# A change to a kernel

A Trainium2 kernel in raw Bass. Each change is traced through the code before it is run; then its result is given, and at the end why.

## The inputs

From the reference program:

~~~python
D_MODEL = 2048
BATCH = 1
SEQ = 256
DEPTH = 1
CHUNK = 64
RET_WIDTH = D_MODEL // 2
RET_HEADS = 8
RET_HEAD_DIM = RET_WIDTH // RET_HEADS
SSM_WIDTH = D_MODEL - RET_WIDTH
SSM_GROUP = 16
SSM_GROUPS = SSM_WIDTH // SSM_GROUP
SSM_STATE = 64
D_FF = -(-8 * D_MODEL // (3 * 256)) * 256
IN_WIDTH = 4 * RET_WIDTH + SSM_WIDTH
ROPE_BASE = 10000.0
EPS = 1e-6
kernel_name = "hybrid_retention_s5_block"
_drawn_inputs = setup_inputs
def setup_inputs(seed: int = 0) -> dict:
    key = jax.random.key(seed)
    ks = jax.random.split(key, 24)
    f32 = jnp.float32
    L = DEPTH
    def nrm(k, shape, scale):
        return jax.random.normal(k, shape, f32) * scale
    def gain(k, shape):
        return 1.0 + 0.02 * jax.random.normal(k, shape, f32)
    n = jnp.arange(SSM_STATE, dtype=f32)
    return {
        "x": nrm(ks[0], (BATCH, SEQ, D_MODEL), 1.0),
        "norm_mix_g": gain(ks[1], (L, D_MODEL)),
        "w_in": nrm(ks[2], (L, D_MODEL, IN_WIDTH), D_MODEL ** -0.5),
        "ret_gn_g": gain(ks[3], (L, RET_WIDTH)),
        "ssm_a_re": -0.5 + 0.01 * nrm(ks[4], (L, SSM_GROUPS, SSM_STATE), 1.0),
        "ssm_a_im": math.pi * n + 0.01 * nrm(ks[5], (L, SSM_GROUPS, SSM_STATE), 1.0),
        "ssm_log_dt": jax.random.uniform(ks[6], (L, SSM_GROUPS), f32, math.log(1e-3), math.log(1e-1)),
        "ssm_b_re": nrm(ks[7], (L, SSM_GROUPS, SSM_STATE, SSM_GROUP), (2 * SSM_GROUP) ** -0.5),
        "ssm_b_im": nrm(ks[8], (L, SSM_GROUPS, SSM_STATE, SSM_GROUP), (2 * SSM_GROUP) ** -0.5),
        "ssm_c_re": nrm(ks[9], (L, SSM_GROUPS, SSM_GROUP, SSM_STATE), (2 * SSM_STATE) ** -0.5),
        "ssm_c_im": nrm(ks[10], (L, SSM_GROUPS, SSM_GROUP, SSM_STATE), (2 * SSM_STATE) ** -0.5),
        "ssm_d": nrm(ks[11], (L, SSM_WIDTH), 1.0),
        "ssm_w_glu": nrm(ks[12], (L, SSM_WIDTH, SSM_WIDTH), SSM_WIDTH ** -0.5),
        "ssm_b_glu": nrm(ks[13], (L, SSM_WIDTH), 0.01),
        "ssm_out_g": gain(ks[14], (L, SSM_WIDTH)),
        "w_out": nrm(ks[15], (L, D_MODEL, D_MODEL), D_MODEL ** -0.5),
        "norm_ffn_g": gain(ks[16], (L, D_MODEL)),
        "w_gate": nrm(ks[17], (L, D_MODEL, D_FF), D_MODEL ** -0.5),
        "w_up": nrm(ks[18], (L, D_MODEL, D_FF), D_MODEL ** -0.5),
        "w_down": nrm(ks[19], (L, D_FF, D_MODEL), D_FF ** -0.5),
        "norm_final_g": gain(ks[20], (D_MODEL,)),
    }
def setup_inputs(seed=0):
    import zlib
    import numpy as np
    out = dict(_drawn_inputs(seed))
    spreads = {}
    factors = {'norm_mix_g': 2.801,
     'ret_gn_g': 54.652,
     'ssm_a_re': 200.0,
     'ssm_b_glu': 45.616,
     'ssm_out_g': 100.96,
     'norm_ffn_g': 18.974,
     'norm_final_g': 23.685,
     'ssm_a_im': 44.008,
     'ssm_log_dt': 45.848,
     'ssm_b_re': 61.48,
     'ssm_b_im': 60.192,
     'ssm_c_re': 60.696,
     'ssm_c_im': 61.384}
    for name, (base, spread) in spreads.items():
        noise = np.random.default_rng([zlib.crc32(name.encode()), seed]).standard_normal(out[name].shape)
        drawn = base * np.exp(spread * noise) if base else spread * noise
        out[name] = __import__('jax').numpy.asarray(drawn.astype(out[name].dtype))
    for name, factor in factors.items():
        out[name] = (out[name] * factor).astype(out[name].dtype)
    return out
~~~

## The kernel

This version passes the check below. Parts that the changes do not touch are left out, as marked.

~~~python
from contextlib import ExitStack
import numpy as np
import concourse.bass as bass
from concourse import mybir
P = 128
D_MODEL = 2048
SEQ = 256
TOK = SEQ // P
CHUNK = 64
HEADS = 8
HEAD_DIM = 128
RET_W = D_MODEL // 2
GROUPS, STATE, CH = 64, 64, 16
D_FF = -(-8 * D_MODEL // (3 * 256)) * 256
IN_W = 5 * RET_W
KB = D_MODEL // P
NCOL = 512
EPS = 1e-6
# ... lines 19 to 22 left out
RAW = 4
SPL = 4
CK = 2 * NCOL
GRP = KB // 2
# ... lines 27 to 34 left out
FG = D_FF // NCOL
# ... lines 36 to 42 left out
V_MIX, V_FFN, V_BGLU, V_OUTG, V_RETG, V_SGN, V_TURN, V_COUNT = 0, 16, 32, 40, 48, 56, 58, 59
# ... lines 44 to 55 left out
U_TR = (12, 19)
WB_AT = (13, 15, 18, 20, 22, 24, 26, 28)
TR_AT = (15, 17, 21, 23, 25, 27, 29, 31)
V_AT = (21, 23, 25, 27, 29, 31, 33, 35)
LAST_V_AT = V_AT[-1] + 2
ANGLE_AT = (23, 27)
TURN_AT = (26, 31)
# ... lines 63 to 76 stand in the diff
HEAD_AT = (61, 62, 65, 66, 75, 76, 78, 79)
STATS_AT = (67, 71, 81, 83)
NORM_AT = (81, 85)
RET_TR = (83, 85)
SG_DUE = 4 + GRP - 1 + 8 * GRP + 5
Y1T_MM = (70, 72, 74, 76)
Y1T_OUT = (74, 76, 78, 80)
Y1T_AT = (79, 84)
GLU_ORDER = ((0, 0), (1, 0), (0, 1), (1, 1), (2, 0), (2, 1), (3, 0), (3, 1))
# ... lines 86 to 99 stand in the diff
        return ctx.enter_context(nc.sbuf_tensor(name, shape, dt))
    def overlay(*layers):
        made, size = {}, 0
        for layer in layers:
            with ExitStack() as scope:
                for name, shape, dt in layer:
                    made[name] = scope.enter_context(nc.sbuf_tensor(name, shape, dt))
                size = max(size, sum(4 * int(np.prod(s[1:])) for _, s, _ in layer))
# ... lines 108 to 111 left out
    with ctx:
        raw = sb("raw", [P, RAW, CK])
        w_hi = sb("w_hi", [P, SPL, CK], F32R)
# ... lines 115 to 117 left out
        m = overlay(
            [("actB_hi", [P, 8, SEQ], F32R), ("actB_lo", [P, 8, SEQ], F32R)],
            [("ffT_hi", [P, 4, SEQ], F32R), ("ffT_lo", [P, 4, SEQ], F32R), ("ff_act", [P, TOK, NCOL], F32)],
        )
        actB_hi, actB_lo, ffT_hi, ffT_lo, ff_act = (m[k] for k in ("actB_hi", "actB_lo", "ffT_hi", "ffT_lo", "ff_act"))
        m = overlay([("x2", [P, TOK, D_MODEL], F32)],
                    [("state", [P, GROUPS, NCH], F32), ("swapped", [P, GROUPS, NCH], F32)],
                    [("below_kT", [P, GROUPS, NCH], F32), ("kT", [P, HEADS, SEQ], F32)],
                    [("warm", [P, NCOL], F32)])
        x2, state, swapped, kT, warm = (m[k] for k in ("x2", "state", "swapped", "kT", "warm"))
# ... lines 128 to 134 left out
        m = overlay(
# ... lines 136 to 139 left out
            [("x_tok", [P, TOK, D_MODEL], F32)],
            [("g_final", [P, D_MODEL], F32)],
# ... lines 142 to 162 left out
        m = overlay(
            [("b_im", [P, GROUPS, CH], F32), ("above_b_im", [P, 2, GROUPS, CH], F32), ("b_re", [P, GROUPS + 1, CH], F32),
             ("c", [P, 2, GROUPS, CH], F32), ("pr", [P, LOC + 1, GROUPS], F32), ("pi", [P, LOC + 1, GROUPS], F32)],
            [("qs", [P, TOK, NCOL], F32), ("qr", [P, TOK, NCOL], F32), ("rot", [P, TOK, NCOL], F32)],
            [("zT", [P, 8, SEQ], F32), ("sqT", [P, 8, SEQ], F32), ("y1T", [P, 8, SEQ], F32)],
            [("x_gain", [P, TOK, D_MODEL], F32)],
        )
        b_im, b_re, c_tab, pr, pi = (m[k] for k in ("b_im", "b_re", "c", "pr", "pi"))
        qs, qr, rot, zT, sqT, y1T, x_gain = (m[k] for k in ("qs", "qr", "rot", "zT", "sqT", "y1T", "x_gain"))
# ... lines 172 to 191 left out
        ss = sb("ss", [P, 5, TOK])
        ss4 = sb("ss4", [P, 2, 4, TOK])
        rstd = sb("rstd", [P, 5, TOK])
# ... lines 195 to 198 left out
        ps = ctx.enter_context(nc.psum_tensor("ps", [P, 8, NCOL], F32))
        R_MIX, R_SSM, R_FFN, R_FIN = range(4)
# ... lines 201 to 206 left out
        d_xtok = [sem(f"d_xtok{i}") for i in range(TOK)]
        d_b, d_c = sem("d_b"), sem("d_c")
        d_swap_back = [sem(f"d_swap_back{i}") for i in range(2)]
        d_dec = [sem(f"d_dec{i}") for i in range(2)]
        d_ktab = [sem(f"d_ktab{i}") for i in range(TBUF)]
        d_kst = [sem(f"d_kst{i}") for i in range(2)]
# ... lines 213 to 219 stand in the diff
            "bn_ready rret_ready ret_ready retT_mm ret_hi ret_lo y_mm y1_ready zero_ready vt_ready vT_mm y1T_mm y1T_ready y1T_hi_ready y1T_lo_ready sig_ready "
            "zT_ready sqT_ready ssm_hi ssm_lo sq_added ssq_mm ssq_ready cols_added last_added h2_mm h2_hi h2_lo x2_sq silu_ready ff_ready "
            "ffT_mm ffT_hi_ready ffT_lo_ready fin_sq gain_done fin_ready fin1_ready last_mm"
        ).split()
        S = {n: sem(n) for n in names}
        block = ctx.enter_context(nc.Block())
        def x_cols(kb):
            first = VEC_COLS + SEQ * kb + (3 * GROUPS if kb >= 2 else 0)
            return slice(first, first + SEQ)
        def in_col(n):
            return IN_COLS[n // GRP]
        def chunk_source(n):
# ... lines 232 to 247 left out
            return w[k * P:(k + 2) * P, c * NCOL:(c + 1) * NCOL].rearrange("(b p) n -> p b n", p=P)
# ... lines 249 to 258 left out
        def s5_group(b):
            return slice(BG * b, BG * (b + 1))
        raw2 = raw[:].rearrange("p s (b n) -> p s b n", b=2)
        raw4 = raw[:].rearrange("p s (b n) -> p s b n", b=4)
        kst_w = kst[:].rearrange("p u h (d c) -> p u h d c", c=CH)
        def state_half(h):
            at = slice(HALF * h, HALF * (h + 1))
# ... lines 266 to 269 left out
        def _(sp):
            def load(n, src, turn=None):
                slot = n % RAW
                if turn is not None:
                    sp.wait_ge(S["low_done"], turn * TURN + (n - RAW + 1))
                elif n >= RAW:
                    sp.wait_ge(S["low_done"], n - RAW + 1)
                glu = turn is None and GLU0 <= n < RET0
# ... lines 278 to 284 left out
            def before(n):
                if n < KB // 2:
                    at = slice((0, PAR_COL)[n] if n < 2 else x_cols(2 * n).start, x_cols(2 * n + 1).stop)
# ... lines 288 to 307 left out
                if n == GLU0 + 9:
                    sp.wait_ge(S["y1T_mm"], 4)
                    sp.wait_ge(S["score_mm"], HEADS)
                    sp.dma_start(x2[:], A["x_tok"]).then_inc(d_xres, 16)
# ... lines 312 to 317 left out
            with sp.Fori(0, FG - 1) as j:
                for c in range(TURN):
                    if c < 2 * GRP:
                        w = A["w_gate"] if c < GRP else A["w_up"]
                        k = 2 * (c % GRP)
                        src = w[k * P:(k + 2) * P, bass.ds((j + 1) * NCOL, NCOL)]
                    else:
                        col, k = divmod(c - 2 * GRP, 2)
                        src = A["w_down"][bass.ds(j * (4 * P) + 2 * k * P, 2 * P), col * NCOL:(col + 1) * NCOL]
                    load(LOOP0 + c, src.rearrange("(b p) n -> p b n", p=P), turn=j)
            for c in range(GRP):
                col, k = divmod(c, 2)
                row = (FG - 1) * 4 * P + 2 * k * P
                load(TAIL0 + c, A["w_down"][row:row + 2 * P, col * NCOL:(col + 1) * NCOL]
                     .rearrange("(b p) n -> p b n", p=P))
            for i, (t, at) in enumerate(OUT_PARTS):
                sp.wait_ge(S["fin_ready"], i + 1)
                sp.dma_start(out[:, t, at], x_gain[:, t, at]).then_inc(d_out, 16)
            sp.wait_ge(d_out, 16 * (len(OUT_PARTS) + 1))
        @block.scalar
        def _(act):
            def high(n, turn=None, at=None):
                if turn is None:
                    act.wait_ge(d_raw[n % RAW], 16 * (n // RAW + 1))
                    if n >= SPL:
                        act.wait_ge(S["pe_done"], n - SPL + 1)
                    s = n
                else:
# ... lines 346 to 351 stand in the diff
                for kb in (2 * r, 2 * r + 1):
                    nc.scalar.activation(act_block(kb, 0), x_in[:, x_cols(kb)], ACT.Copy, scale=vec[:, V_MIX + kb:V_MIX + kb + 1]
                                         ).then_inc(S["xh_ready"], 1)
            act.dma_start(raw2[:, 0], chunk_source(0)).then_inc(d_raw[0], 16)
            act.wait_ge(S["warm_ready"], 1)
            nc.scalar.activation(half[:, 0:1], warm[:, 0:1], ACT.Copy).then_inc(S["table_ready"], 1)
            def ret_out(p):
                act.wait_ge(S["head_mm"], 2 * p + 2)
                nc.scalar.activation(ret[:, 2 * p:2 * p + 2].rearrange("p h s -> p (h s)"), ps[:, 7],
                                     ACT.Copy).then_inc(S["out_free"], 1)
            def turn_table(h, step):
                c, s = flat(cos[h][:]), flat(sin[h][:])
                if step == 0:
                    act.wait_ge(S["angles_ready"], h + 1)
                    ins = nc.scalar.activation(s, c, ACT.Sin, scale=vec[:, V_TURN:V_TURN + 1])
                else:
                    act.wait_ge(S["turn_step"], 4 * h + step)
                    if step == 1:
                        ins = nc.scalar.activation(c, c, ACT.Sin, scale=3.1415925)
                    elif step == 2:
                        ins = nc.scalar.activation(c, c, ACT.Square, scale=float(np.sqrt(2.0)))
                    else:
                        act.wait_ge(S["const_ready"], 1)
                        ins = nc.scalar.activation(c, c, ACT.Identity, bias=ones[:], scale=-1.0)
                ins.then_inc(S["turn_step"], 1)
            def qk_evac(i):
                act.wait_ge(S["qk_mm"], i + 1)
                if i < 2:
                    act.wait_ge(S["state_ready"], i + 1)
                dst = (qT, kT)[i % 2][:, 4 * (i // 2):4 * (i // 2) + 4]
                nc.scalar.activation(dst.rearrange("p (a b) s -> p a (b s)", a=2), ps[:, 4:6], ACT.Copy
                                     ).then_inc(S["qk_free"], 1)
            def side(n):
                gi, r = divmod(n - 4 - (GRP - 1), GRP)
                if n in (11, 12):
# ... lines 387 to 390 left out
                    nc.scalar.activation(ps[:, 4:8], x_tok[:, t].rearrange("p (a b) -> p a b", a=4), ACT.Square,
                                         accum_out=ss[:, R_MIX, t:t + 1]).then_inc(S["ss_ready"], 1)
                if n == 24:
                    act.wait_ge(d_c, 16)
                    for x, scale in ((0, vec[:, V_SGN + 1:V_SGN + 2]), (1, -1.0)):
                        c_flat = c_tab[:, x].rearrange("p g c -> p (g c)")
                        nc.scalar.activation(c_flat, c_flat, ACT.Copy, scale=scale).then_inc(S["c_ready"], 1)
                if n == 8:
                    act.wait_ge(S["trig_in_ready"], 1)
                    nc.scalar.activation(scr[:, 6], scr[:, 4], ACT.Sin).then_inc(S["trig_ready"], 1)
                    nc.scalar.activation(scr[:, 7], scr[:, 4], ACT.Sin, scale=0.5).then_inc(S["trig_ready"], 1)
# ... lines 402 to 404 left out
                if 0 <= evac < len(IN_COLS):
                    gi = evac
                    c = IN_COLS[gi]
                    if gi == 0:
                        act.wait_ge(S["rstd_mix_ready"], 1)
                    act.wait_ge(S["pe_done"], GRP * (gi + 1))
                    for t in range(TOK):
                        src = ps[:, 2 * (gi % 2) + t]
                        scale = rstd[:, R_MIX, t:t + 1]
                        half_ = (c % 2) * NCOL
                        if c >= 8:
                            dst, func = u_tok[:, t, half_:half_ + NCOL], ACT.Copy
                        elif c >= 6:
                            dst, func = sg[:, t, half_:half_ + NCOL], ACT.Silu
                        elif c >= 4:
                            dst, func = v[:, t, half_:half_ + NCOL], ACT.Copy
                        else:
                            dst, func = qs[:, t], ACT.Copy
                            if gi == 4 and t == 0:
                                act.wait_ge(S["wb_ready"], NB)
                            if t == 0 and gi > 4:
                                act.wait_ge(S["qr_ready"], gi - 4)
                        if gi == 8 and t == 0:
                            act.wait_ge(S["y1T_mm"], 4)
                        nc.scalar.activation(dst, src, func, scale=scale).then_inc(S["proj_free"], 1)
                for h in range(2):
                    if n == U_TR[h] + 4:
                        act.wait_ge(S["uT_mm"], h + 1)
                        nc.scalar.activation(uT[:, 4 * h:4 * h + 4].rearrange("p (a b) s -> p a (b s)", a=2),
                                             ps[:, 4:6], ACT.Copy).then_inc(S["u_copied"], 1)
                for b in range(NB):
# ... lines 436 to 442 left out
                    if n == TR_AT[b] + 4:
# ... lines 444 to 446 left out
                        nc.scalar.activation(wbT[:, b % 2].rearrange("p (a g) s -> p a (g s)", a=2), ps[:, 4:6],
                                             ACT.Copy).then_inc(S["wbT_ready"], 1)
                    if n == (V_AT + (LAST_V_AT,))[b + 1] + 4:
# ... lines 450 to 452 left out
                        for x, to in enumerate((state, swapped)):
                            nc.scalar.activation(to[:, s5_group(b), 1:],
                                                 ps[:, 6, 2 * P * x:2 * P * (x + 1)].rearrange("p (g k) -> p g k", g=BG)
                                                 [:, :, 0:NCH - 1], ACT.Copy).then_inc(S["v_free"], 1)
                    if n == V_AT[b] + 4:
# ... lines 458 to 461 left out
                        nc.scalar.activation(vt[:, :, 0:P], sums, ACT.Copy).then_inc(S["vt_ready"], 1)
                        nc.scalar.activation(vt[:, :, P:], sums[:, :, 0:STATE], ACT.Copy).then_inc(S["vt_ready"], 1)
# ... lines 464 to 472 left out
                    if n == Y_AT[b] + 4:
                        act.wait_ge(S["y_mm"], b + 1)
                        if b == 0:
                            act.wait_ge(S["state_ready"], 2)
# ... lines 477 to 479 left out
                for h in range(2):
                    if 0 <= n - TURN_AT[h] < 4:
                        turn_table(h, n - TURN_AT[h])
                    if n == DECAYS_AT[h]:
# ... lines 484 to 486 left out
                        else:
                            act.wait_ge(S["scanned"], 1)
                        nc.scalar.activation(decays[:, :, 1:], scr[:, 0, HALF * h:HALF * (h + 1)].unsqueeze(2)
                                             .to_broadcast([P, HALF, NCH - 1]), ACT.Copy
                                             ).then_inc(S["decays_ready"], 1)
# ... lines 492 to 525 left out
            def glu_pair(p):
                act.wait_ge(S["pe_done"], GLU0 + GLU_END[p])
# ... lines 528 to 531 left out
            def glu_half(q):
                act.wait_ge(S["zT_ready"], q + 1)
                nc.scalar.activation(sqT[:, 4 * q:4 * q + 4], zT[:, 4 * q:4 * q + 4], ACT.Square
                                     ).then_inc(S["sqT_ready"], 1)
                for c in range(4):
                    c8 = 4 * q + c
                    nc.scalar.activation(actB_hi[:, c8], zT[:, c8], ACT.Copy,
                                         scale=vec[:, V_OUTG + c8:V_OUTG + c8 + 1]).then_inc(S["ssm_hi"], 1)
            def ret_high(q):
                for p in (2 * q, 2 * q + 1):
                    act.wait_ge(S["retT_mm"], p + 1)
                    for h in range(2):
                        nc.scalar.activation(actA_hi[:, 2 * p + h], ps[:, 4 + p, SEQ * h:SEQ * (h + 1)], ACT.Copy,
                                             scale=vec[:, V_RETG + 2 * p + h:V_RETG + 2 * p + h + 1]
                                             ).then_inc(S["ret_hi"], 1)
            def h2_high(c):
                act.wait_ge(S["h2_mm"], c + 1)
                for k in range(4):
                    kb = 4 * c + k
                    src = ps[:, 4 + 2 * (c % 2) + k // 2, SEQ * (k % 2):SEQ * (k % 2 + 1)]
                    nc.scalar.activation(h2(kb, 0), src, ACT.Copy, scale=vec[:, V_FFN + kb:V_FFN + kb + 1]
                                         ).then_inc(S["h2_hi"], 1)
            def x2_square(c):
                act.wait_ge(S["cols_added"], 5 + c)
                for t in range(TOK):
                    if c or t:
                        act.wait_ge(S["x2_sq"], 2 * c + t)
                    nc.scalar.activation(sqT[:, 0:2].rearrange("p a s -> p (a s)"),
                                         x2[:, t, NCOL * c:NCOL * (c + 1)], ACT.Square,
                                         accum_out=ss4[:, 0, c, t:t + 1]).then_inc(S["x2_sq"], 1)
# ... lines 562 to 570 left out
            def silu(chunks):
                act.wait_ge(S["pe_done"], chunks)
                for t in range(TOK):
                    nc.scalar.activation(ff_act[:, t], ps[:, t], ACT.Silu, scale=rstd[:, R_FFN, t:t + 1]
                                         ).then_inc(S["silu_ready"], 1)
            def ffT_high(count):
                act.wait_ge(S["ffT_mm"], count)
                nc.scalar.activation(ffT_hi[:].rearrange("p (a b) s -> p a (b s)", a=2), ps[:, 4:6], ACT.Copy
# ... lines 579 to 583 left out
            def turn(j, last=False):
                for c in range(SPL, TURN + SPL):
                    high(None, turn=j, at=LOOP0 + c)
# ... lines 587 to 589 left out
                    if last and c == 2 * GRP + 8:
                        act.wait_ge(S["ffT_mm"], FG)
                        nc.scalar.activation(ffE_hi[:].rearrange("p (a b) s -> p a (b s)", a=2), ps[:, 0:2], ACT.Copy
                                             ).then_inc(S["ffT_hi_ready"], 1)
            with act.Fori(0, FG - 2) as j:
                turn(j)
            turn(FG - 2, last=True)
            for c in range(SPL, GRP):
                high(TAIL0 + c)
            for i, (t, at) in enumerate(LAST_ORDER):
                act.wait_ge(S["last_added"], i + 1)
                if i:
# ... lines 602 to 610 stand in the diff
                                 ).then_inc(S["fin1_ready"], 1)
            act.wait_ge(S["fin1_ready"], 1)
            act.dma_start(out[:, 1, at], x_gain[:, 1, at]).then_inc(d_out, 16)
        @block.vector
        def _(dve):
            steps = [0]
            def link(ins):
                steps[0] += 1
                ins.then_inc(S["dve_step"], 1)
                dve.wait_ge(S["dve_step"], steps[0])
            tt, ts, stt = nc.vector.tensor_tensor, nc.vector.tensor_scalar, nc.vector.scalar_tensor_tensor
            def low(n, turn=None, at=None):
                if turn is None:
                    dve.wait_ge(S["high_done"], n + 1)
                    s = n
                else:
                    s = at
                    dve.wait_ge(S["high_done"], turn * TURN + (s + 1))
                tt(w_lo[:, s % SPL], raw[:, s % RAW], w_hi[:, s % SPL].bitcast(F32), ALU.subtract
                   ).then_inc(S["low_done"], 1)
            nc.vector.memset(warm[:], 0.0).then_inc(S["warm_ready"], 1)
            def xl(r):
                dve.wait_ge(S["xh_ready"], 2 * r + 2)
                for kb in (2 * r, 2 * r + 1):
                    last = gain_low(act_block(kb, 1), x_in[:, x_cols(kb)], V_MIX + kb, act_block(kb, 0))
                last.then_inc(S["xl_ready"], 1)
# ... lines 637 to 641 left out
            def modulus():
# ... lines 643 to 645 left out
                link(tt(scr[:, 9], scr[:, 9], scr[:, 12], ALU.add))
                link(nc.vector.reciprocal(scr[:, 9], scr[:, 9]))
            def angles():
# ... lines 649 to 651 left out
                link(ts(scr[:, 3], scr[:, 2], 1 / (2 * np.pi), MAGIC, ALU.mult, ALU.add))
                link(ts(scr[:, 3], scr[:, 3], -MAGIC, None, ALU.add))
                link(stt(scr[:, 8], scr[:, 3], -C1, scr[:, 2], ALU.mult, ALU.add))
                link(stt(scr[:, 11], scr[:, 3], -C2, scr[:, 8], ALU.mult, ALU.add))
                link(stt(scr[:, 10], scr[:, 3], -C3, scr[:, 11], ALU.mult, ALU.add))
                ts(scr[:, 4], scr[:, 10], -3.1415925, 3.1415925, ALU.max, ALU.min).then_inc(S["trig_in_ready"], 1)
                link(ts(scr[:, 11], scr[:, 10], LOC / (2 * np.pi), None, ALU.mult))
                link(ts(scr[:, 3], scr[:, 11], MAGIC, None, ALU.add))
                link(stt(scr[:, 2], scr[:, 3], -MAGIC, scr[:, 11], ALU.add, ALU.subtract))
            def complex_mul(o_r, o_i, x_r, x_i, y_r, y_i, t_r, t_i):
# ... lines 662 to 666 left out
                link(tt(o_i, o_i, t_i, ALU.add))
            def s5_params():
# ... lines 669 to 672 left out
                link(ts(scr[:, 8], scr[:, 8], -2.0, 1.0, ALU.mult, ALU.add))
# ... lines 674 to 677 left out
                link(ts(scr[:, 8], pr[:, 1], -1.0, None, ALU.add))
# ... lines 679 to 713 left out
            def wb_table(b):
# ... lines 715 to 723 left out
                tt(o, o, t, ALU.add).then_inc(S["wb_ready"], 1)
# ... lines 725 to 735 left out
            def angle_table(h):
# ... lines 737 to 744 left out
                stt(flat(c[:]), flat(s[:]), -MAGIC, flat(c[:]), ALU.add, ALU.subtract).then_inc(S["angles_ready"], 1)
            def scan_states(h):
                dve.wait_ge(S["v_free"], NB * (h + 1))
                dve.wait_ge(S["turn_step"], 4 * h + 4)
                dve.wait_ge(S["decays_ready"], h + 1)
# ... lines 750 to 753 left out
                nc.vector.tensor_tensor_scan(x, flat(decays[:]), x, 0.0, ALU.mult, ALU.add).then_inc(S["scanned"], 1)
            def turn_back(h):
                dve.wait_ge(S["scanned"], h + 1)
# ... lines 757 to 760 left out
                tt(x, x, y, ALU.subtract).then_inc(S["state_ready"], 1)
# ... lines 762 to 765 left out
            def cl_table(b):
# ... lines 767 to 779 left out
                tt(o, o, cl_t[:], ALU.add).then_inc(S["cl_ready"], 1)
            def rotate(i):
                if i == 0:
                    dve.wait_ge(d_rope, 16)
                dve.wait_ge(S["proj_free"], 2 * (4 + i) + 2)
# ... lines 785 to 797 left out
                tt(qr[:], qr[:], rot[:], ALU.add).then_inc(S["qr_ready"], 1)
# ... lines 799 to 814 left out
            def normalise(q):
                dve.wait_ge(S["rret_ready"], q + 1)
                dve.wait_ge(S["proj_free"], 18 + 2 * q)
# ... lines 818 to 852 left out
            def out_col_ret(c):
                if c == 0:
                    dve.wait_ge(d_xres, 16)
                dve.wait_ge(S["pe_done"], RET0 + 4 * (c + 1))
                cols = x2[:, :, NCOL * c:NCOL * (c + 1)]
                b0 = 2 * (c % 2)
                tt(cols, ps[:, b0:b0 + 2], cols, ALU.add).then_inc(S["cols_added"], 1)
            def out_col_ssm(c):
                if c == 0:
                    dve.wait_ge(S["rstd_ssm_ready"], 1)
                dve.wait_ge(S["pe_done"], SSM0 + 4 * (c + 1))
# ... lines 864 to 868 left out
            def ff(count, chunks):
                dve.wait_ge(S["pe_done"], chunks)
# ... lines 871 to 879 left out
            def down_col(chunks, before, c):
                dve.wait_ge(S["pe_done"], chunks)
# ... lines 882 to 884 left out
                tt(cols, ps[:, b0:b0 + 2], cols, ALU.add).then_inc(S["cols_added"], 1)
            def side(n):
# ... lines 887 to 905 left out
                for b in range(NB):
# ... lines 907 to 910 left out
                    if n == K_AT[b] + 4:
                        dve.wait_ge(S["kpsum_free"], b + 1)
                        diag = kst_w[:, b % 2, :, LOC - 1]
                        tt(diag, diag, dtmp[:, 2 * b:2 * b + 2], ALU.add).then_inc(S["kst_ready"], 1)
                for i in range(4):
                    if n == QK_AT[i]:
# ... lines 917 to 932 left out
                if n == RET0 + SQUARES_AT:
                    dve.wait_ge(S["sqT_ready"], 2)
                    for k in (4, 2):
                        if k < 4:
                            dve.wait_ge(S["sq_added"], 1)
                        tt(sqT[:, 0:k], sqT[:, 0:k], sqT[:, k:2 * k], ALU.add).then_inc(S["sq_added"], 1)
                if n == RET0 + SQUARES_AT + 5:
                    dve.wait_ge(S["ssq_mm"], 1)
                    ts(ss[:, R_SSM], ps[:, 4, 0:TOK], 1 / RET_W, EPS, ALU.mult, ALU.add).then_inc(S["ssq_ready"], 1)
# ... lines 942 to 960 left out
            def turn(j, last=False):
                for c in range(SPL, TURN + SPL):
                    low(None, turn=j, at=LOOP0 + c)
# ... lines 964 to 975 left out
            with dve.Fori(0, FG - 2) as j:
                turn(j)
            turn(FG - 2, last=True)
            def add_col(col):
                at = slice(NCOL * col, NCOL * (col + 1))
                dve.wait_ge(S["pe_done"], TAIL0 + 2 * col + 2)
                dve.wait_ge(S["cols_added"], 4 * (FG - 1) + col + 5)
                for t in range(TOK):
                    tt(x2[:, t, at], ps[:, 6 - 2 * (col % 2) + t], x2[:, t, at], ALU.add
                       ).then_inc(S["last_added"], 1)
            def gain_col(col):
                at = slice(NCOL * col, NCOL * (col + 1))
# ... lines 988 to 1009 stand in the diff
            add_col(0)
            gain_col(0)
            low(TAIL0 + 6)
# ... lines 1013 to 1025 stand in the diff
            def link(ins):
                steps[0] += 1
                ins.then_inc(S["pool_step"], 1)
                pool.wait_ge(S["pool_step"], steps[0])
            tt, ts = nc.gpsimd.tensor_tensor, nc.gpsimd.tensor_scalar
            def rsqrt(dst, src, ready, width=TOK):
                tt(dst, src, half[:, 0:width], ALU.pow).then_inc(ready, 1)
# ... lines 1033 to 1040 left out
            tt(scr[:, 0], e_tile, par[:, 2], ALU.pow).then_inc(S["dt_ready"], 1)
            pool.wait_ge(S["dt_ready"], 1)
            link(tt(scr[:, 1], par[:, 0], scr[:, 0], ALU.mult))
            tt(scr[:, 5], e_tile, scr[:, 1], ALU.pow).then_inc(S["pow_ready"], 1)
            pool.wait_ge(S["ss_ready"], 2)
            link(ts(ss[:, R_MIX], ss[:, R_MIX], 1 / D_MODEL, EPS, ALU.mult, ALU.add))
            rsqrt(rstd[:, R_MIX], ss[:, R_MIX], S["rstd_mix_ready"])
            pool.wait_ge(S["pe_done"], 1)
            nc.gpsimd.memset(state[:, :, 0], 0.0)
            nc.gpsimd.memset(swapped[:, :, 0], 0.0).then_inc(S["zero_ready"], 1)
            def u_local(h):
# ... lines 1052 to 1055 left out
                groups = slice(HALF * h, HALF * (h + 1))
# ... lines 1057 to 1080 left out
            pool.wait_ge(S["scanned"], 1)
# ... lines 1082 to 1084 left out
            pool.wait_ge(S["scanned"], 2)
# ... lines 1086 to 1091 left out
            for q in range(2):
# ... lines 1093 to 1097 left out
                at = slice(8 * q, 8 * q + 8)
                link(ts(rv[:, at], mv[:, at, 1], 1.0, EPS, ALU.mult, ALU.add))
                rsqrt(rret[:, at], rv[:, at], S["rret_ready"], 8)
            pool.wait_ge(S["ssq_ready"], 1)
            rsqrt(rstd[:, R_SSM], ss[:, R_SSM], S["rstd_ssm_ready"])
            for c in range(1, 4):
                pool.wait_ge(S["x2_sq"], 2 * c + 2)
                link(tt(ss4[:, 0, 0], ss4[:, 0, 0], ss4[:, 0, c], ALU.add))
# ... lines 1106 to 1124 stand in the diff
            def three(o, x_hi, x_lo, h, l, first, last):
                mm(o, x_hi, h, start=first, stop=False)
                mm(o, x_hi, l, start=False, stop=False)
                return mm(o, x_lo, h, start=False, stop=last)
            def column_chunk(n, s, blocks, banks, first, last):
                for k in range(2):
                    at = slice(NCOL * k, NCOL * (k + 1))
                    hi, lo = blocks[k]
                    for t in range(TOK):
                        tok = slice(P * t, P * (t + 1))
                        ins = three(ps[:, banks + t], hi[:, tok], lo[:, tok], w_hi[:, s, at], w_lo[:, s, at],
                                    first and k == 0, last and k == 1)
                        if 2 * k + t == 3:
                            ins.then_inc(S["pe_done"], 1)
# ... lines 1139 to 1148 stand in the diff
                for k, t, at, tok in parts:
                    mm(ps[:, banks + t], blocks[k][1][:, tok], w_hi[:, s, at], start=False, stop=False)
                ready(n)
                for k, t, at, tok in parts:
                    ins = mm(ps[:, banks + t], blocks[k][0][:, tok], w_lo[:, s, at], start=False, stop=last and k == 1)
                ins.then_inc(S["pe_done"], 1)
            def ready(n, turn=None):
                pe.wait_ge(S["low_done"], n + 1 if turn is None else turn * TURN + (n + 1))
# ... lines 1157 to 1162 left out
            def u_transposes(h):
                pe.wait_ge(S["proj_free"], 2 * h + 2)
# ... lines 1165 to 1185 left out
            def k_tables(b):
# ... lines 1187 to 1194 left out
                for g in range(BG):
                    h, q = divmod(g, 4)
                    gg = BG * b + g
                    ins = mm(ps[32 * q:32 * q + 32, K_BANK[b], P * h:P * (h + 1)],
# ... lines 1199 to 1210 left out
            def chunk_inputs(b):
# ... lines 1212 to 1216 left out
                for a in range(2):
                    for q in range(4):
                        ins = mm(ps[32 * q:32 * q + 32, 7, P * a:P * (a + 1)], u_loc[:, BG * b + 4 * a + q],
# ... lines 1220 to 1243 left out
            def head(h):
                pe.wait_ge(S["sT_ready"], h + 1)
                if h == 0:
                    pe.wait_ge(S["proj_free"], 8)
# ... lines 1248 to 1259 left out
            def y_batch(b):
                pe.wait_ge(S["state_ready"], b // HB + 1)
# ... lines 1262 to 1302 left out
            def channel_squares():
# ... lines 1304 to 1306 left out
                for t in range(TOK):
                    for k in range(2):
                        ins = mm(ps[:, 4, t:t + 1], sqT[:, k, P * t:P * (t + 1)], ones[:], start=(k == 0), stop=(k == 1))
                ins.then_inc(S["ssq_mm"], 1)
            def h2_transposes(c):
# ... lines 1312 to 1316 left out
                for k in range(4):
                    for t in range(TOK):
                        at = (k % 2) * SEQ + t * P
                        col = P * (4 * c + k)
                        ins = tr(ps[:, 4 + 2 * (c % 2) + k // 2, at:at + P], x2[:, t, col:col + P], ident[:])
# ... lines 1322 to 1329 left out
            def side(n):
# ... lines 1331 to 1335 left out
                for b in range(NB):
                    if n == TR_AT[b]:
                        wb_transposes(b)
                    if n == K_AT[b]:
                        k_tables(b)
                    if n == Y_AT[b]:
# ... lines 1342 to 1347 left out
                for i in range(4):
                    if n == QK_TR[i]:
# ... lines 1350 to 1355 left out
                for r in range(4):
                    if n == Y1T_MM[r]:
                        y1_transposes(r)
                for q in range(2):
                    if n == RET_TR[q]:
                        ret_transposes(q)
                c, r = divmod(n - (SSM0 + 5), 4)
# ... lines 1363 to 1370 stand in the diff
                    pe.wait_ge(S["proj_free"], 2 * gi - 2)
                chunk_by_kinds(n, act_pair(2 * i), 2 * (gi % 2), i == 0, i == GRP - 1)
                side(n)
            for n in range(GLU0, RET0):
                pair, half_ = GLU_ORDER[n - GLU0]
                if half_ == 0:
                    if pair < 2:
                        pe.wait_ge(S["proj_free"], 18 + 2 * pair)
# ... lines 1379 to 1382 left out
                for k in range(4):
                    hi, lo = (x[:, k] for x in y1T_parts[half_])
                    for j in range(2):
                        at = slice(SEQ * k + P * j, SEQ * k + P * (j + 1))
                        o = ps[:, 2 * (pair % 2) + j, 0:SEQ]
                        first, last = half_ == 0 and k == 0, half_ == 1 and k == 3
                        mm(o, w_hi[:, n % SPL, at], hi, start=first, stop=False)
                        mm(o, w_hi[:, n % SPL, at], lo, start=False, stop=False)
                        ins = mm(o, w_lo[:, n % SPL, at], hi, start=False, stop=last)
                ins.then_inc(S["pe_done"], 1)
# ... lines 1393 to 1418 left out
            def turn(j, final=False):
                for c in range(TURN):
# ... lines 1421 to 1427 left out
                    ready(LOOP0 + c, turn=j)
# ... lines 1429 to 1440 left out
            with pe.Fori(0, FG - 2) as j:
                turn(j)
# ... lines 1443 to 1451 left out
            for i, (t, cols) in enumerate(LAST_ORDER[4:]):
                tok = slice(P * t, P * (t + 1))
                col, start = divmod(cols.start, NCOL)
                width = cols.stop - cols.start
# ... lines 1456 to 1531 left out
~~~

## The check

Each version is built for the chip and then run in the instruction-level simulator with its race detector on. The run must end, and the outputs must be finite and agree with the reference within bounds. A version can fail by a data race, a semaphore race, a deadlock, NaN or inf, wrong values, a read of memory that it has not written, or a refusal by the build. The simulator fills memory that was never written with NaN and refuses most reads of bytes that still belong to an earlier tile. The race detector takes semaphore waits and drains, with what follows from them, as order. Queue order serves between TensorE's matmuls and transposes, except in the row-tile case below; on another engine it does not order a compute instruction's write after an earlier compute instruction's read, whatever the distance. It also counts as data races, when nothing orders them, two engines on one PSUM bank and 32-partition quadrant, reads included; two matmuls from different row tiles of one tiling mode into one bank and quadrant; and two Pool instructions in which different Q7 cores both read or both write the same 16 partitions, the cores being counted from each operand's start partition. A wait on an engine's compute instruction covers its earlier compute instructions. Most reads of SBUF or PSUM bytes last written under another tensor's name are refused, padding included.

## Change 1, to the kernel above

~~~diff
--- before.py
+++ after.py
@@ -63,14 +63,14 @@
 DECAYS_AT = (30, 36)
 FACTOR_AT = 29
 SCAN_AT = (32, 40)
-BACK_AT = (35, 43)
-CL_AT = (30, 36, 38, 45, 47, 50, 55, 60)
-K_AT = (33, 38, 40, 46, 49, 52, 57, 62)
-Y_AT = (43, 47, 49, 55, 57, 65, 67, 71)
+BACK_AT = (35, 45)
+CL_AT = (30, 36, 38, 42, 47, 50, 55, 60)
+K_AT = (33, 38, 40, 44, 49, 52, 57, 62)
+Y_AT = (43, 47, 49, 53, 57, 65, 67, 71)
 K_BANK = (4, 5, 6, 6, 6, 6, 6, 6)
 Y_BANK = (7, 7, 7, 7, 7, 6, 6, 6)
-QK_AT = (48, 53, 59, 67)
-QK_TR = (50, 55, 65, 69)
+QK_AT = tuple(GRP * (gi + 1) + 3 for gi in (4, 5, 6, 7))
+QK_TR = (45, 53, 65, 69)
 SCORE_AT = (58, 58, 61, 62, 72, 72, 75, 76)
 DECAY_AT = (62, 62, 65, 66, 76, 76, 79, 80)
 DECAY_LOAD = (55, 55, 65, 66, 70, 71, 80, 81)
@@ -86,14 +86,14 @@
 GLU_END = (3, 4, 6, 8)
 SIDE_FIRST = (GLU0 + 3, GLU0 + 4)
 SIDE_FIRST_LOW = (GLU0 + 4,)
-WARM = 4
 SQUARES_AT = 8
 LAST_ORDER = tuple((t, slice(NCOL * c, NCOL * (c + 1))) for c, t in ((0, 0), (0, 1), (1, 0), (1, 1), (2, 0), (3, 0), (2, 1))
                    ) + ((1, slice(1536, 1792)), (1, slice(1792, 2048)))
 LAST_SUM = ((1, 0), (1, 0), (1, 1), (1, 1), (1, 2), (1, 3), (1, 2), (1, 3), (0, 0))
 LAST_BANK = (6, 0, 7, 1, 2)
-OUT_PARTS = ((0, slice(0, 1024)), (0, slice(1024, 2048)), (1, slice(0, 640)), (1, slice(640, 1280)))
-ACT_PART = slice(1280, 2048)
+OUT_PARTS = ((0, slice(0, 1024)), (0, slice(1024, 2048)),
+             (1, slice(768, 1024)), (1, slice(1024, 1536)), (1, slice(1536, 2048)))
+ACT_PART = slice(0, 768)
 def build(nc, A, out):
     ctx = ExitStack()
     def sb(name, shape, dt=F32):
@@ -213,7 +213,7 @@
         d_rope, d_dsk, d_ident, d_xres, d_gfin, d_out = (sem(n) for n in (
             "d_rope", "d_dsk", "d_ident", "d_xres", "d_gfin", "d_out"))
         names = (
-            "high_done low_done pe_done xh_ready xl_ready proj_free dve_step pool_step angles_ready turn_step decays_ready scanned state_ready "
+            "first_high high_done low_done pe_done xh_ready xl_ready proj_free dve_step pool_step angles_ready turn_step decays_ready scanned state_ready "
             "const_ready warm_ready table_ready c_ready ss_ready rstd_mix_ready rstd_ssm_ready rstd_ffn_ready rstd_fin_ready dt_ready trig_in_ready "
             "trig_ready pow_ready uT_mm u_copied cl_ready wb_ready wb0_ready wb_mm k_mm wbT_ready "
             "kpsum_free kst_ready r8_ready b_pad_ready v_mm v_free qr_ready qk_mm qk_free score_mm sT_ready head_mm out_free "
@@ -346,6 +346,10 @@
                     s = at
                     act.wait_ge(d_raw[s % RAW], turn * (16 * TURN // RAW) + 16 * (s // RAW + 1))
                     act.wait_ge(S["pe_done"], turn * TURN + (s - SPL + 1))
+                if turn is None and n == 0:
+                    nc.scalar.activation(w_hi[:, 0, 0:NCOL], raw[:, 0, 0:NCOL], ACT.Copy).then_inc(S["first_high"], 1)
+                    nc.scalar.activation(w_hi[:, 0, NCOL:], raw[:, 0, NCOL:], ACT.Copy).then_inc(S["high_done"], 1)
+                    return
                 nc.scalar.activation(w_hi[:, s % SPL], raw[:, s % RAW], ACT.Copy).then_inc(S["high_done"], 1)
             def xh(r):
                 act.wait_ge(d_xT[r], 16)
@@ -602,9 +606,9 @@
                     act.wait_ge(S["fin_sq"], i)
                 kind, slot = LAST_SUM[i]
                 nc.scalar.activation(y1T[:, 0:2].rearrange("p a s -> p (a s)")[:, 0:at.stop - at.start],
-                                     x2[:, t, at], ACT.Square,
+                                     x2[:, t, at], ACT.Square, scale=D_MODEL ** -0.5,
                                      accum_out=ss4[:, kind, slot, t:t + 1]).then_inc(S["fin_sq"], 1)
-            act.wait_ge(S["gain_done"], 7)
+            act.wait_ge(S["gain_done"], 2)
             act.wait_ge(S["rstd_fin_ready"], 2)
             at = ACT_PART
             nc.scalar.activation(x_gain[:, 1, at], x_gain[:, 1, at], ACT.Copy, scale=rstd[:, R_FIN, 1:2]
@@ -988,22 +992,24 @@
                 dve.wait_ge(S["last_added"], 2 * col + 2)
                 tt(x_gain[:, :, at], x2[:, :, at], g_final[:, at].unsqueeze(1).to_broadcast([P, TOK, NCOL]),
                    ALU.mult).then_inc(S["gain_done"], 1)
-            def finish_part(i):
+            def add_part(i):
                 t, at = LAST_ORDER[i]
                 dve.wait_ge(S["last_mm"], i - 3)
                 if i == 4:
                     dve.wait_ge(S["cols_added"], 4 * FG + 4)
                 tt(x2[:, t, at], ps[:, LAST_BANK[i - 4], 0:at.stop - at.start], x2[:, t, at], ALU.add
                    ).then_inc(S["last_added"], 1)
+            def gain_part(i):
+                t, at = LAST_ORDER[i]
                 dve.wait_ge(S["last_added"], i + 1)
                 tt(x_gain[:, t, at], x2[:, t, at], g_final[:, at], ALU.mult).then_inc(S["gain_done"], 1)
-            def scale_parts(which):
-                dve.wait_ge(S["gain_done"], 4 + 3 * which)
-                dve.wait_ge(S["rstd_fin_ready"], which + 1)
-                for t, at in OUT_PARTS:
-                    if t == which:
-                        ts(x_gain[:, t, at], x_gain[:, t, at], rstd[:, R_FIN, t:t + 1], None, ALU.mult
-                           ).then_inc(S["fin_ready"], 1)
+            def scale_part(i):
+                t, at = OUT_PARTS[i]
+                if i in (0, 2):
+                    dve.wait_ge(S["gain_done"], 4 + 3 * t)
+                    dve.wait_ge(S["rstd_fin_ready"], t + 1)
+                ts(x_gain[:, t, at], x_gain[:, t, at], rstd[:, R_FIN, t:t + 1], None, ALU.mult
+                   ).then_inc(S["fin_ready"], 1)
             dve.wait_ge(d_gfin, 16)
             low(TAIL0 + 4)
             low(TAIL0 + 5)
@@ -1013,13 +1019,20 @@
             add_col(1)
             low(TAIL0 + 7)
             gain_col(1)
-            finish_part(4)
-            finish_part(5)
-            scale_parts(0)
-            finish_part(6)
-            finish_part(7)
-            finish_part(8)
-            scale_parts(1)
+            add_part(4)
+            gain_part(4)
+            add_part(5)
+            gain_part(5)
+            add_part(6)
+            scale_part(0)
+            add_part(7)
+            scale_part(1)
+            add_part(8)
+            gain_part(6)
+            gain_part(7)
+            gain_part(8)
+            for i in range(2, len(OUT_PARTS)):
+                scale_part(i)
         @block.gpsimd
         def _(pool):
             steps = [0]
@@ -1106,19 +1119,20 @@
             link(ts(ss[:, R_FFN], ss4[:, 0, 0], 1 / D_MODEL, EPS, ALU.mult, ALU.add))
             rsqrt(rstd[:, R_FFN], ss[:, R_FFN], S["rstd_ffn_ready"])
             pool.wait_ge(S["fin_sq"], 4)
-            link(tt(ss4[:, 1, 0], ss4[:, 1, 0], ss4[:, 1, 1], ALU.add))
+            mean = ss[:, R_FIN]
+            link(tt(mean, ss4[:, 1, 0], ss4[:, 1, 1], ALU.add))
+            link(ts(mean, mean, 1.0, EPS, ALU.mult, ALU.add))
             for t in range(TOK):
                 one = slice(t, t + 1)
-                mean = ss[:, R_FIN, one]
                 pool.wait_ge(S["fin_sq"], 5 + 2 * t)
-                link(tt(ss4[:, 1, 0, one], ss4[:, 1, 0, one], ss4[:, 1, 2, one], ALU.add))
+                link(tt(mean[:, one], mean[:, one], ss4[:, 1, 2, one], ALU.add))
                 pool.wait_ge(S["fin_sq"], 6 + 2 * t)
-                link(tt(mean, ss4[:, 1, 0, one], ss4[:, 1, 3, one], ALU.add))
-                link(ts(mean, mean, 1 / D_MODEL, EPS, ALU.mult, ALU.add))
+                rest = ss4[:, 1, 3, one]
                 if t:
+                    link(tt(mean[:, one], mean[:, one], rest, ALU.add))
                     pool.wait_ge(S["fin_sq"], 9)
-                    link(ts(mean, ss4[:, 0, 0, one], 1 / D_MODEL, mean, ALU.mult, ALU.add))
-                rsqrt(rstd[:, R_FIN, one], mean, S["rstd_fin_ready"], 1)
+                    rest = ss4[:, 0, 0, one]
+                ts(rstd[:, R_FIN, one], rest, mean[:, one], -0.5, ALU.add, ALU.pow).then_inc(S["rstd_fin_ready"], 1)
         @block.tensor
         def _(pe):
             mm, tr = nc.tensor.matmul, nc.tensor.transpose
@@ -1139,10 +1153,15 @@
             def chunk_by_kinds(n, blocks, banks, first, last):
                 s = n % SPL
                 parts = [(k, t, slice(NCOL * k, NCOL * (k + 1)), slice(P * t, P * (t + 1))) for k in range(2) for t in range(TOK)]
-                pe.wait_ge(S["high_done"], n + 1)
+                if n:
+                    pe.wait_ge(S["high_done"], n + 1)
+                else:
+                    pe.wait_ge(S["first_high"], 1)
                 if n < GRP:
                     pe.wait_ge(S["xh_ready"], 2 * n + 2)
                 for k, t, at, tok in parts:
+                    if n == 0 and (k, t) == (1, 0):
+                        pe.wait_ge(S["high_done"], 1)
                     mm(ps[:, banks + t], blocks[k][0][:, tok], w_hi[:, s, at], start=first and k == 0, stop=False)
                 if n < GRP:
                     pe.wait_ge(S["xl_ready"], n + 1)
@@ -1363,8 +1382,8 @@
                 if r == 0 and 0 <= c < 4:
                     h2_transposes(c)
             pe.wait_ge(S["warm_ready"], 1)
-            for _ in range(WARM):
-                mm(ps[:, 7], warm[:, 0:P], warm[:], start=True, stop=True)
+            for width in (NCOL, NCOL, NCOL // 2):
+                mm(ps[:, 7, 0:width], warm[:, 0:P], warm[:, 0:width], start=True, stop=True)
             for n in range(N_IN):
                 gi, i = divmod(n, GRP)
                 if i == 0 and gi >= 2:
~~~

### Trace

1. The diff in order.
- Schedule: BACK_AT[1] 43→45, CL_AT[3] 45→42, K_AT[3] 46→44, Y_AT[3] 55→53, QK_AT becomes (43, 51, 59, 67), QK_TR[0:2] becomes (45, 53). PSUM banks 4 to 7 are touched, with `state`, `swapped`, `qr`, `qT`, `kT`.
- `WARM` goes; OUT_PARTS has five parts, and ACT_PART is columns 0:768.
- Semaphore `first_high` is new. ACT splits `high(0)` in two, and PE splits its wait in chunk 0.
- ACT squares gain a scale; its last scaling waits `gain_done` 2.
- DVE splits `finish_part` and `scale_parts` and reorders them.
- Pool sums into `ss[:, R_FIN]` and fuses the final add and pow.
- Warm matmuls have widths 512, 512, 256 on bank 7.

2. Does QK_AT match the projection evacuations? GRP is 8, and ACT has `gi, r = divmod(n - 4 - (GRP - 1), GRP)`, which starts group 4 at n = 43 and group 5 at 51. The line that sets `evac` is left out. `rotate(0)` waits `proj_free` 10, the tenth evacuation, and ACT's group 4 waits `pe_done` 40 and `wb_ready` NB. The WB tables end at DVE index 28, so no wait points at a later DVE step. Group 5's evacuation into `qs` waits `qr_ready` 1, which `rotate(0)` gives.

3. Does the early `rotate(0)` overwrite live tables? In floats per partition, `b_im` is 0:1024, the filler `above_b_im` 1024:3072, `b_re` 3072:4112. `qs` lies at 0:1024, `qr` at 1024:2048, `rot` at 2048:3072. So `qr` and `rot` lie wholly on the filler, which the printed unpacking does not even name; `c`, `pr` and `pi` start above 4112. `cl_table`s after index 43 keep their inputs.

4. `rotate(0)` at 43 now precedes `turn_back(1)` at 45, while before it followed. `qk_evac(0)` waits only `state_ready` 1. Could it write `qT` over bytes that `turn_back(1)` still uses? The overlay of `qT` is left out. ACT's side for n = 47 has `if n == Y_AT[b] + 4`, and for b = 0 `act.wait_ge(S["state_ready"], 2)`. The index for `qk_evac(0)` is left out, but with the lag of 4 used elsewhere it is 49, so ACT has already passed that wait. `qk_evac(1)` waits `state_ready` 2 itself, as `kT` lies on `swapped`.

5. Can that wait at ACT 47 block for ever? DVE needs `high_done` 46 for `low(45)`, given before ACT's side 47. `scan_states(1)` stays at 40, and Pool waits `scanned` 2. PE's `y_batch(4)` needs `state_ready` 2 at 57. Nothing that `state_ready` 2 depends on needs ACT beyond 47 on the printed lines.

6. PSUM for transposes at PE 45, banks 4 and 5. The last users are `k_tables(0)` and `k_tables(1)` at 33 and 38, evacuated, with the lag of 4, by ACT at 37 and 42. If the transposes wait `qr_ready` 1, DVE got there through `proj_free` 10, given by ACT at 43, after those evacuations; a wait on a compute instruction covers earlier compute instructions of that engine. The body of the transposes is left out. The second set at 53 follows the evacuation of the first at 49.

7. `k_tables(3)` at 44 uses bank 6, as `k_tables(2)` at 40 does, whose evacuation falls on ACT side 44. ACT's `high(44)` needs only `pe_done` 41, so PE waiting at its side 44 is not a cycle. Entries 49 and 52 are even closer. `y_batch(3)` at 53 on bank 7 follows `y_batch(2)` at 49, evacuated at 53; `high(53)` needs `pe_done` 50. This also moves forward.

8. `cl_table(3)` at DVE 42 precedes `y_batch(0)` at PE 43. If the table had three slots and waited for that batch, DVE would stop before `low(43)`, which PE chunk 43 needs: a cycle. With four slots there is none. The depth and wait stand in lines left out, so this stays a risk and no finding. The load behind `d_rope`, now needed at 43, is likewise left out.

9. `first_high`. `high(0)` writes `w_hi[:, 0, 0:NCOL]` then the rest, after the one `d_raw[0]` wait. PE reads columns 0:512 for k = 0 after `first_high` 1 and, at `(k, t) == (1, 0)`, waits `high_done` 1. `parts` is ordered k first, so no k = 1 matmul precedes it. `high_done` still rises once for n = 0, and `low(0)` waits for it, covering both writes. In turns n is None and `turn is None` is false, so the branch is skipped.

10. Warm matmuls. `warm[:, 0:width]` stays inside 512 columns, `start=True` each, one PSUM bank. The only printed use of `WARM` is replaced.

11. Squares. With `scale=D_MODEL ** -0.5` each accumulator holds sum(x²)/2048. Pool at `fin_sq` 4 adds slots 0 and 1 for both tokens into `ss[:, R_FIN]`, then adds EPS once. For t = 0: slot 2 after 5, then slot 3 after 6 as `rest`. For t = 1: slot 2 after 7, slot 3 after 8, `ss4[:, 0, 0]` after 9. LAST_SUM gives exactly these places. Both dropped 1/D_MODEL factors are thus replaced.

12. The last Pool `ts` computes (rest + mean)^-0.5 with a [P, 1] scalar and an immediate. Is it legal on Pool? All operands are SBUF fp32 of width 1, the earlier code mixed an immediate and a pointer in `ts` and used `ALU.pow` on Pool. The Trainium skill does not list the two-op forms of that engine; a small risk remains. Every preceding write of `mean` is linked, so the read is ordered.

13. DVE tail. `last_added` is 4 after the two `add_col`; `add_part` 4 to 8 give 5 to 9 in that order. `gain_done` is 2 after the columns, then 3, 4 from parts 4 and 5. `scale_part(0)` waits 4 and `rstd_fin_ready` 1, which needs `fin_sq` 6, hence `last_added` 6: already given. Then `add_part(7)`, `scale_part(1)`, `add_part(8)`, giving 9. Gains 6 to 8 raise `gain_done` to 7, and `scale_part(2)` waits 4 + 3 = 7 and `rstd_fin_ready` 2, which needs `fin_sq` 9. No cycle.

14. Does `last_mm` match the order? Adds still run i = 4 to 8 with waits 1 to 5, as the banks 6, 0, 7, 1, 2 expect. PE's tail is left out but no add is reordered against another.

15. ACT's part. `gain_done` 2 means `gain_col(0)` and `gain_col(1)`, columns 0:1024 of both tokens, written before other gains. ACT scales t = 1, 0:768 in place; DVE scales 768:1024, 1024:1536, 1536:2048. These are disjoint and cover 2048. `y1T[:, 0:2]`, the scratch of the squares, starts at float 4096, where `x_gain` ends. `fin_ready` reaches 5 and `d_out` 6 × 16 = 96, equal to `16 * (len(OUT_PARTS) + 1)`.

16. Weighing. No fault follows from the printed lines. The riskiest new access is the early `qT` write against `turn_back(1)`, closed by `act.wait_ge(S["state_ready"], 2)` in the first y evacuation, given the lag of 4. Next is the unseen slot wait in `cl_table(3)`, which could deadlock, then the unseen rope load. The forecast is a pass, with deadlock as the main alternative.

Verdict before the run: it passes the check (chance of passing: 72 in 100).

### Result

The version was refused by the build.

~~~text
AssertionError: tensor_scalar on nc.gpsimd: op0=add and op1=pow must each be one of bypass, add, subtract, mult, max, min, is_equal, is_gt, is_ge, is_le, is_lt, the Pool engine's TENSOR_SCALAR op set (neuron-cc: NCC_IXCG966 "Instruction engine check failed (Pool)"; a bit-vector op pair is a Vector-engine-only form there, NCC_IBIR766). not_equal and the bit-vector ops run on nc.vector.tensor_scalar; divide, pow, mod and abs_max on neither engine's tensor_scalar
  line 1547, in kernel: build(nc, A, out)
  line 1036, in build: @block.gpsimd
  line 1135, in _: ts(rstd[:, R_FIN, one], rest, mean[:, one], -0.5, ALU.add, ALU.pow).then_inc(S["rstd_fin_ready"], 1)
~~~

## Trying a fix

Step 12 asked whether the last Pool `ts` is legal and let it stand as a small risk; the message settles it. In `tensor_scalar` on `nc.gpsimd`, `op1=pow` is outside the Pool op set, while `op0=add` is inside it. The earlier `ALU.pow` on Pool stood in `tt`, as in `rsqrt`, so it was no precedent for `ts`. The line that change 1 added, with `rest`, `mean[:, one]` and `-0.5`, sets off the refusal. The repair has to take the power through `tensor_tensor`: add `rest` into `mean[:, one]` under `link`, then call `rsqrt` with width 1, as the kernel before the change did. Moving the step to DVE would not help, since the message excludes pow from that `tensor_scalar` too. The other printed Pool `ts` calls use only mult and add.

~~~diff
--- before.py
+++ after.py
@@ -1133,5 +1133,6 @@
                     pool.wait_ge(S["fin_sq"], 9)
                     rest = ss4[:, 0, 0, one]
-                ts(rstd[:, R_FIN, one], rest, mean[:, one], -0.5, ALU.add, ALU.pow).then_inc(S["rstd_fin_ready"], 1)
+                link(tt(mean[:, one], mean[:, one], rest, ALU.add))
+                rsqrt(rstd[:, R_FIN, one], mean[:, one], S["rstd_fin_ready"], 1)
         @block.tensor
         def _(pe):
~~~

Both replacement operations have forms that the passing kernel already ran on Pool, and `link` makes the power wait for the sum. `rstd_fin_ready` still rises once per token, and `pool_step` is counted by `link` itself. The scaled squares and the early addition of `EPS` stay. The build stopped before any simulation, so the moved schedule is still unproven: the unseen wait in `cl_table(3)` or the rope load could show a deadlock or a race. A pass remains likelier. Chance of passing: 77 in 100.

The patched version passed the check.

The run confirms that the build accepts the split form and that the moved schedule, simulated for the first time, meets no race, deadlock or wrong value; the patched version was not run on a chip. The patch cures the fault for the check. It gives up only the fused add and power: each token takes an add under `link` and then the power, two Pool instructions where the change had one. The route through `tensor_tensor` is the nearest repair and not the only one, as "has to" suggests: for a reciprocal square root the Trainium skill (ScalarE: Activation LUTs) names a reciprocal on VectorE followed by a `Sqrt` ACTIVATE.

## Why change 1 failed

The rule comes from the build's message: an op is legal for an instruction on an engine, and Pool's `tensor_scalar` has its own short op set. Before the change, the final power went through `rsqrt`, a `tensor_tensor` against `half`, so these lines never met the limit. The check is made as the instruction is created, before any wait is simulated.

On a chip. The build refuses this version, so no program exists and nothing reaches a chip.

The trace in hindsight. Step 12 asked the right question of the right line, then reduced it to "a small risk" on the ground that the earlier code used "`ALU.pow` on Pool". The printed uses there are all `tt`: `tt(dst, src, half[:, 0:width], ALU.pow)`, `tt(scr[:, 0], e_tile, par[:, 2], ALU.pow)` and `tt(scr[:, 5], e_tile, scr[:, 1], ALU.pow)`. The step carried a legal op from one instruction to another.

The code gave a hint: `rsqrt` takes its exponent from the tile `half`, where an immediate would have been simpler. Step 16 then ranked the `qT` write, a deadlock and the rope load, and dropped the legality risk.

The deadlock of step 8 and the late rope load did not appear: the patched version keeps those schedule lines and passed. The counts in steps 11, 13 and 15 hold.

To carry over. When a change puts an op into another instruction or on another engine, check it against the op set of that instruction on that engine; `pow` accepted in Pool's `tensor_tensor` does not make it legal in `tensor_scalar`.
